# A change to a kernel

A Trainium2 kernel in raw Bass. Each change is traced through the code before it is run; then its result is given, and at the end why.

## The inputs

From the reference program:

~~~python
D_MODEL = 1024
BATCH = 1
SEQ = 512
DEPTH = 1
HEAD_DIM = 64
NA_HEADS = 8
NA_WIDTH = NA_HEADS * HEAD_DIM
NA_ROWS = 8
NA_COLS = 16
GRID_W = 64
DIL_PAIRS = ((128, 1), (512, 4), (2048, 16))
NB_GROUPS = len(DIL_PAIRS)
NB_HEADS_PER_GROUP = 4
NB_HEADS = NB_GROUPS * NB_HEADS_PER_GROUP
NB_WIDTH = NB_HEADS * HEAD_DIM
ALIBI_MAX_EXP = 8.0
LOCAL_QBLOCK = 64
D_FF = 2816
N_IN = 3 * NA_WIDTH + 3 * NB_WIDTH + 2 * D_MODEL
NORM_EPS = 1e-6
ATTN_SCALE = HEAD_DIM ** -0.5
DEPTH_2 = 2
CHUNK = 64
Q_BLOCK = 128
N_MIXERS = 4
GW = D_MODEL // N_MIXERS
HG = GW // HEAD_DIM
CG = GW // HG
DQ = HEAD_DIM // 2
RW_DECAY_RANK = 32
RW_A_RANK = 32
RW_GATE_RANK = 64
RW_GN_EPS = 64e-5
SG_CHUNK = 128
FFN_CONV = 3
ROPE_THETA = 10000.0
EPS = 1e-6
NEG_INF = -1e30
A_SIZES = [GW, GW, GW, RW_DECAY_RANK, RW_A_RANK, RW_GATE_RANK]
B_SIZES = [GW, GW, GW]
C_SIZES = [GW, GW]
D_SIZES = [GW, GW, GW, HG]
GROUP_COLS = [sum(A_SIZES), sum(B_SIZES), sum(C_SIZES), sum(D_SIZES)]
def setup_inputs(seed=0):
    out = dict(first_inputs(seed))
    for name, value in second_inputs(seed + 1).items():
        if name != "x":
            out[name + "_2"] = value
    return out
def setup_inputs(seed=0):
    import zlib
    import numpy as np
    out = dict(_drawn_inputs(seed))
    spreads = {}
    factors = {'ffn2_post_g': 3.532,
     'ada_b_2': 2.67,
     'norm1_g_2': 4.674,
     'norm2_g_2': 4.237,
     'rw_w0_2': 4.168,
     'rw_w_up_2': 4.879,
     'rw_a0_2': 8.0,
     'rw_k_k_2': 200.0,
     'rw_k_a_2': 8.0,
     'rw_ln_g_2': 64.0,
     'rw_ln_b_2': 200.0,
     'df_lam_q1_2': 43.882,
     'df_lam_k1_2': 42.815,
     'df_lam_q2_2': 8.0,
     'df_lam_k2_2': 64.0,
     'df_q_g_2': 8.0,
     'df_k_g_2': 8.0,
     'df_sub_g_2': 200.0,
     'sg_b_2': 23.163,
     'sg_ln_g_2': 35.69,
     'sg_ln_b_2': 64.0,
     'fx_q_g_2': 67.842,
     'fx_k_g_2': 65.933,
     'fx_f_b_2': 34.454,
     'ffn_conv_b_2': 22.806}
    for name, (base, spread) in spreads.items():
        noise = np.random.default_rng([zlib.crc32(name.encode()), seed]).standard_normal(out[name].shape)
        drawn = base * np.exp(spread * noise) if base else spread * noise
        out[name] = jnp.asarray(drawn.astype(out[name].dtype))
    for name, factor in factors.items():
        out[name] = (out[name] * factor).astype(out[name].dtype)
    return out
~~~

## The kernel

This version passes the check below. Parts that the changes do not touch are left out, as marked.

~~~python
from contextlib import ExitStack, contextmanager
import numpy as np
import concourse.bass as bass
from concourse import mybir
F32 = mybir.dt.float32
F32R = mybir.dt.float32r
ALU = mybir.AluOpType
ACT = mybir.ActivationFunctionType
AX = mybir.AxisListType
P = 128
T = 512
NT = T // P
D = 1024
KD = D // P
FF = 2816
KF = FF // P
HD = 64
EPS = 1e-6
NEG = -1e30
RAW = 4
HI = 4
LO = 2
PRIME = 64
AHEAD = 2
BT = 896
class Counts:
    def __init__(self, known):
        self.known, self.names, self.value = known, {}, {}
        self.scope, self.stream, self.now = "", "", 0
    def bind(self, sems):
        self.sems = sems
    def of(self, stream, i, name):
        return f"{stream}.{i}/{name}"
    def turn(self, stream, i):
        self.stream, self.now = stream, i
    @contextmanager
    def layer(self, l):
        self.scope = f"L{l}."
        yield l
        self.scope = ""
    def mark(self, sem, name):
        self.value[sem] = self.value.get(sem, PRIME) + 1
        self.names[self.scope + name] = (sem, self.value[sem])
        if self.stream:
            self.names[self.scope + self.of(self.stream, self.now, name)] = (sem, self.value[sem])
        return self.sems[sem], 1
    def done(self, name, back=0):
        if not self.known or back > self.now:
            return self.sems["pe"], PRIME
        full = self.scope + name
        if self.stream:
            turn = self.scope + self.of(self.stream, self.now - back, name)
            full = turn if turn in self.known else full
        sem, value = self.known[full if full in self.known else name]
        return self.sems[sem], value
    def mine(self, sem):
        return self.sems[sem], self.value.get(sem, PRIME)
def pack(w):
    a, b = w.shape
    return w.reshape(a // P, P, b // P, P).transpose(2, 1, 0, 3).reshape(b // P, P, a)
def by_time(x, n):
    return x[:, n * P:n * P + P]
def grid_order(x):
    return x.rearrange("p (r n c) -> p r n c", n=NT, c=16)
def block_order(x):
    return x.rearrange("p (n r c) -> p r n c", n=NT, c=16)
def by_class(x, n):
    return x.rearrange("p (i r) -> p r i", r=NT)[:, n, :]
def columns(v):
    return np.asarray(v).reshape(-1, P).T
class Stream:
    def __init__(self, name, first, passes, chunks, per_layer=0):
        self.name, self.first, self.passes, self.chunks = name, first, passes, chunks
        self.body, self.per_layer = len(chunks), per_layer
        assert passes == 1 or self.body % RAW == 0
        self.end = first + passes * self.body
    def number(self, i, j, layer):
        return i * self.body + (self.first + j) + (layer * self.per_layer if self.per_layer else 0)
    def turn(self, i, j, layer):
        return i * (self.body // RAW) + (self.first + j) // RAW + (
            layer * (self.per_layer // RAW) if self.per_layer else 0)
class Machine:
    def __init__(self, nc, ctx, m):
# ... lines 84 to 90 stand in the diff
        self.landed = [sem(f"weights_landed{s}") for s in range(RAW)]
        self.hi_made, self.lo_made = sem("weight_hi_made"), sem("weight_lo_made")
        self.chunk_done = sem("chunk_multiplied")
        self.const_landed = sem("constants_landed")
        self.x_landed, self.stored = [sem(f"x_landed{q}") for q in range(4)], sem("output_stored")
        self.c_landed = sem("c_landed")
# ... lines 97 to 112 stand in the diff
        self.top += -(-size // 32) * 32
        assert self.top <= self.nc.sbuf_usable_end, (name, self.top)
        return t
    def need(self, eng, *names):
        for name in names:
            eng.wait_ge(*self.m.done(name))
    def alias(self, name, shape, dt, offset):
        return self.nc.alloc_sbuf_tensor_at(name, shape, dt, offset=offset)
    def sp_stream(self, sp, s, arrays, layer=0, part=None, after=None, each=None, late=None):
        def one(i, j):
            arr, per, off, kt = s.chunks[j]
            slot = (s.first + j) % RAW
            sp.wait_ge(self.lo_made, s.number(i, j, layer) + (PRIME + 1 - RAW))
            index = i * per + off
            if s.per_layer:
                index = index + layer * (arrays[arr].shape[0] // 2)
            sp.dma_start(self.raw[slot][:, 0:kt * P], arrays[arr][index]).then_inc(self.landed[slot], 16)
            if after is not None and j == 3:
                after(i)
            if late is not None and j == 7:
                late(i)
            if each is not None and i == 0:
                each(j)
        if part is None:
            self.run(sp, s, one)
        elif part == "head":
            self.run(sp, s, one, 0, 1)
        else:
            self.run(sp, s, one, 1)
    def run(self, eng, s, one, first=0, after=None):
        for i in range(first, s.passes if after is None else after):
            self.m.turn(s.name, i)
            for j in range(s.body):
                one(i, j)
        self.m.turn("", 0)
    def act_hi(self, act, s, i, j, layer=0):
        slot = (s.first + j) % RAW
        act.wait_ge(self.landed[slot], s.turn(i, j, layer) * 16 + 16)
        act.wait_ge(self.chunk_done, s.number(i, j, layer) + (PRIME + 1 - HI))
        act.activation(self.whi[slot][:, :], self.raw[slot][:, :], ACT.Copy).then_inc(self.hi_made, 1)
    def pool_stream(self, pool, s, layer=0, part=None, head=0):
        def one(i, j):
            kt = s.chunks[j][3]
            slot, lo = (s.first + j) % RAW, (s.first + j) % LO
            pool.wait_ge(self.hi_made, s.number(i, j, layer) + (PRIME + 1))
            pool.wait_ge(self.chunk_done, s.number(i, j, layer) + (PRIME + 1 - LO))
            pool.tensor_tensor(self.wlo[lo][:, 0:kt * P], self.raw[slot][:, 0:kt * P],
                               self.whi[slot][:, 0:kt * P].bitcast(F32), ALU.subtract).then_inc(self.lo_made, 1)
        if part is not None:
            for j in part:
                one(0, j)
        else:
            for j in range(head, s.body):
                one(0, j)
            self.run(pool, s, one, 1)
    def chunk_ready(self, eng, s, i, j, layer=0):
        eng.wait_ge(self.chunk_done, s.number(i, j, layer) + (PRIME + 1))
    def pe_tile(self, pe, s, j, k, bank, hi, lo, first, last):
        wh, wl = self.whi[(s.first + j) % RAW], self.wlo[(s.first + j) % LO]
        b = slice(k * P, k * P + P)
        pe.matmul(bank[:, :], wh[:, b], hi[:, k, :], start=first, stop=False)
        pe.matmul(bank[:, :], wh[:, b], lo[:, k, :], start=False, stop=False)
        return pe.matmul(bank[:, :], wl[:, b], hi[:, k, :], start=False, stop=last)
    def pe_chunk(self, pe, s, i, j, bank, hi, lo, layer=0, first=True, last=True, tiles=None, order=None):
        order = range(s.chunks[j][3]) if order is None else order
        pe.wait_ge(self.lo_made, s.number(i, j, layer) + (PRIME + 1))
        for n, k in enumerate(order):
            if tiles is not None:
                for name in [tiles(k)] if isinstance(tiles(k), str) else tiles(k):
                    pe.wait_ge(*self.m.done(name))
            ins = self.pe_tile(pe, s, j, k, bank, hi, lo, first and n == 0, last and n == len(order) - 1)
        ins.then_inc(self.chunk_done, 1)
    def pe_two(self, pe, s, banks, hi, lo, layer, tiles, lag=3, sums=None):
        for k in range(KD + lag):
            if k < KD:
                if k == 0:
                    pe.wait_ge(self.lo_made, s.number(0, 0, layer) + (PRIME + 1))
                pe.wait_ge(*self.m.done(tiles(k)))
# ... lines 191 to 193 left out
            if sums is not None and k >= lag:
                self.square_sum_pe(pe, sums, self.first_squares, k - lag)
# ... lines 196 to 200 left out
    def rms_act(self, act, nm, src, ready, sq=None, landed=None):
        m, sq = self.m, self.sq if sq is None else sq
        for k in range(KD):
# ... lines 204 to 207 left out
            if k == 0:
                act.activation(self.tmp[2][:, 0:1], self.eps, ACT.Sqrt).then_inc(*m.mark("act", f"{nm}.table"))
            act.activation(sq[:, k, :], src[:, k, :], ACT.Square).then_inc(*m.mark("act", f"{nm}.sq{k}"))
        act.wait_ge(*m.done(f"{nm}.sum{KD - 1}"))
        act.activation(self.tmp[2][:, 0:P], self.bank[7][:, 0:P], ACT.Sqrt, bias=self.eps, scale=1.0 / D).then_inc(*m.mark("act", f"{nm}.std"))
    def rms_pe(self, pe, nm, sq=None):
# ... lines 214 to 236 left out
    def post_dve(self, dve, nm, gain, half, h=None, h_gain=None):
# ... lines 238 to 251 left out
    def bare_act(self, act, nm, ready, gain, landed=None, weights=None):
# ... lines 253 to 262 left out
    def bare_std_act(self, act, nm):
        m = self.m
        act.wait_ge(*m.done(f"{nm}.sum{KD - 1}"))
        act.activation(self.tmp[2][:, 0:P], self.bank[7][:, 0:P], ACT.Sqrt, bias=self.eps, scale=1.0 / D).then_inc(*m.mark("act", f"{nm}.std"))
# ... lines 267 to 270 left out
    def pre_dve(self, dve, nm, gain, source=lambda x: x, target=lambda x: x):
# ... lines 272 to 281 left out
    def pre_act(self, act, nm, source=lambda x: x, target=lambda x: x):
# ... lines 283 to 307 left out
class Unit:
    def __init__(self, queries, pieces, sums, chunks):
        self.queries, self.pieces, self.sums, self.chunks = queries, pieces, sums, chunks
        self.wide = pieces[-1].at + pieces[-1].wide
class PairAttention:
    def __init__(self, mc, nm, units, q, k, v, z, pt, turned, o_banks, evac, q_ready, v_ready, hi, lo, staged):
        self.mc, self.nm, self.units = mc, nm, units
# ... lines 315 to 323 left out
    def pe(self, pe):
        mc, m, nm, units = self.mc, self.mc.m, self.nm, self.units
# ... lines 326 to 350 left out
        def values(n):
# ... lines 352 to 365 left out
            for par in range(2):
                factor = mc.inv[:, 2 * (n % 4) + par:2 * (n % 4) + par + 1].to_broadcast([P, HD])
# ... lines 368 to 380 left out
        mc, m, nm = self.mc, self.mc.m, self.nm
# ... lines 382 to 393 left out
    def act(self, act):
        mc, m, nm = self.mc, self.mc.m, self.nm
        for n in self.steps(4):
            if n < self.count:
                w = self.units[n].wide
                for par in range(2):
# ... lines 400 to 402 left out
                    act.activation(z, z, ACT.Exp, bias=mc.negmax[:, s:s + 1], scale=-1.0,
                                   accum_out=mc.sums[:, s:s + 1]).then_inc(*m.mark("act", f"{nm}.e{n}.{par}"))
# ... lines 405 to 417 left out
    def dve(self, dve):
        mc, m, nm = self.mc, self.mc.m, self.nm
        def rows(n):
            u = self.units[n]
            for par in range(2):
# ... lines 423 to 425 left out
                for k, (first, last, table, scale) in enumerate(u.sums):
# ... lines 427 to 429 left out
                    low = mc.negmax if len(u.sums) == 1 else mc.lows
                    c = s if len(u.sums) == 1 else 2 * s + k
# ... lines 432 to 435 left out
                if len(u.sums) == 2:
                    dve.wait_ge(*m.mine("dve"))
                    dve.tensor_tensor(mc.negmax[:, s:s + 1], mc.lows[:, 2 * s:2 * s + 1], mc.lows[:, 2 * s + 1:2 * s + 2],
                                      ALU.min).then_inc(*m.mark("dve", f"{nm}.z{n}.{par}"))
        def invert(n):
# ... lines 441 to 443 left out
            dve.reciprocal(mc.inv[:, s:s + 2], mc.sums[:, s:s + 2]).then_inc(*m.mark("dve", f"{nm}.r{n}"))
# ... lines 445 to 453 left out
        mc, m, nm = self.mc, self.mc.m, self.nm
# ... lines 455 to 469 left out
class Project:
    def __init__(self, mc, stream, hi, lo, ready, put, order=lambda j, x: x, scale=lambda j: 1.0, blocks=False, tiles=None):
        self.tiles = tiles
        self.mc, self.s, self.hi, self.lo, self.ready, self.put = mc, stream, hi, lo, ready, put
        self.order, self.scale, self.blocks = order, scale, blocks
    def pe(self, pe, layer=0):
# ... lines 476 to 481 left out
        if s.passes == 1:
            if self.tiles is not None:
                self.mc.pe_two(pe, s, self.mc.bank, self.hi, self.lo, layer, self.tiles)
            for j in range(2 if self.tiles is not None else 0, s.body):
# ... lines 486 to 493 left out
        s, mc, m = self.s, self.mc, self.mc.m
# ... lines 495 to 519 left out
    def __init__(self, mc, stream, hi, lo, ready, v, groups, second=()):
        self.mc, self.s, self.hi, self.lo, self.ready, self.v, self.groups = mc, stream, hi, lo, ready, v, groups
        self.second = second
    def pe(self, pe, layer=0):
        s, mc, m = self.s, self.mc, self.mc.m
# ... lines 525 to 543 left out
        s, mc, m = self.s, self.mc, self.mc.m
# ... lines 545 to 576 left out
        s, mc, m, b = self.s, self.mc, self.mc.m, self.block
# ... lines 578 to 587 left out
        s, mc, m, b = self.s, self.mc, self.mc.m, self.block
# ... lines 589 to 598 left out
        self.mc, self.s, self.ready, self.block = mc, stream, ready, block
    def pe(self, pe, layer):
        s, mc, m = self.s, self.mc, self.mc.m
# ... lines 602 to 626 left out
        s, mc, m, v = self.s, self.mc, self.mc.m, self.block.v3
# ... lines 628 to 638 left out
        s, mc, m, v = self.s, self.mc, self.mc.m, self.block.v3
# ... lines 640 to 651 left out
        self.mc, self.nm, self.first, self.ready, self.ada = mc, nm, first, ready, ada
        self.begun = False
    def sp(self, sp, i):
        mc, m = self.mc, self.mc.m
# ... lines 656 to 662 left out
        mc, m = self.mc, self.mc.m
# ... lines 664 to 672 left out
class FeedForward:
    def __init__(self, mc, nm, first, ready, ada=(None, None), norm=None):
        self.mc, self.nm, self.ready, self.norm = mc, nm, ready, norm
# ... lines 676 to 683 left out
        self.mc.sp_stream(sp, self.up, arrays, after=lambda i: self.ada_up.sp(sp, i) if i else None, each=begin)
# ... lines 685 to 690 left out
        self.mc.sp_stream(sp, self.down, arrays, after=rows, late=late)
# ... lines 692 to 694 left out
    def pe(self, pe):
        mc, m, nm = self.mc, self.mc.m, self.nm
        tiles = lambda k: f"{self.ready}{k}"
        def up(i, j):
            pe.wait_ge(*m.done(f"{nm}.{'mul' if j % 2 else 'half'}{j // 2}", back=1))
            if i == 0 and j < 2:
                if j == 0:
                    mc.pe_two(pe, self.up, mc.bank, mc.hh, mc.hl, 0, tiles, sums=self.norm)
# ... lines 703 to 718 left out
        mc, m, nm = self.mc, self.mc.m, self.nm
# ... lines 720 to 740 left out
        mc, m, nm = self.mc, self.mc.m, self.nm
# ... lines 742 to 771 left out
class ConvFeedForward(FeedForward):
# ... lines 773 to 782 left out
    def pe(self, pe, layer):
        mc, m, nm = self.mc, self.mc.m, self.nm
        tiles = lambda k: f"{self.ready}{k}"
        def up(i, j):
            pe.wait_ge(*m.done(f"{nm}.tap0{j}", back=1))
            if i == 0 and j < 2:
                if j == 0:
                    mc.pe_two(pe, self.up, mc.bank, mc.hh, mc.hl, layer, tiles)
                return
            mc.pe_chunk(pe, self.up, i, j, mc.bank[j], mc.hh, mc.hl, layer)
        mc.run(pe, self.up, up)
        pe.wait_ge(*m.done(m.of(self.up.name, self.up.passes - 2, f"{nm}.alo1")))
        def down(i, j):
            o, part = divmod(j, 3)
            if part == 0:
                pe.wait_ge(*m.done(f"{nm}.f{o}", back=1))
            if part == 2:
                pe.wait_ge(*m.done(f"{nm}.alo1"))
            mc.pe_chunk(pe, self.down, i, j, mc.bank[o], mc.ah[:, part * 8:, :], mc.al[:, part * 8:, :],
                        layer, first=part == 0, last=part == 2)
        mc.run(pe, self.down, down)
    def act(self, act, layer):
        mc, m, nm = self.mc, self.mc.m, self.nm
        def up(i, j):
            q = j // 2
            mc.act_hi(act, self.up, i, j + AHEAD, layer)
            mc.chunk_ready(act, self.up, i, j, layer)
            act.wait_ge(*m.done(f"{nm}.mul{q}", back=1))
            act.wait_ge(*m.done(f"{nm}.silu{q}", back=1))
            act.activation(mc.tmp[j][:, :], mc.bank[j][:, :], ACT.Identity, scale=self.column("tap2", i * 4 + j), bias=self.column("conv_b", i * 4 + j)).then_inc(*m.mark("act", f"{nm}.tap2{j}"))
            if j % 2:
                act.wait_ge(*m.done(f"{nm}.tap0{j}"))
                act.wait_ge(*m.done(f"{nm}.mul{q}", back=1))
                act.activation(mc.tmp[4 + q][:, :], mc.tmp[j][:, :], ACT.Silu).then_inc(*m.mark("act", f"{nm}.silu{q}"))
                act.wait_ge(*m.done(f"{nm}.mul{q}"))
                act.activation(mc.ah[:, i * 2 + q, :], mc.tmp[6 + q][:, :], ACT.Copy).then_inc(*m.mark("act", f"{nm}.ahi{q}"))
        mc.run(act, self.up, up)
        def down(i, j):
            mc.act_hi(act, self.down, i, j + AHEAD, layer)
        mc.run(act, self.down, down)
    def dve(self, dve, layer):
        mc, m, nm = self.mc, self.mc.m, self.nm
        def up(i, j):
            q = j // 2
            t = mc.tmp[j]
            dve.wait_ge(*m.done(f"{nm}.tap2{j}"))
            for back in (1, 2):
                dve.scalar_tensor_tensor(t[:, back:T], mc.bank[j][:, 0:T - back], self.column(f"tap{2 - back}", i * 4 + j), t[:, back:T], ALU.mult, ALU.add).then_inc(*m.mark("dve", f"{nm}.tap{2 - back}{j}"))
                dve.wait_ge(*m.mine("dve"))
            if j % 2:
                dve.wait_ge(*m.done(f"{nm}.silu{q}"))
                dve.wait_ge(*m.done(f"{nm}.alo{q}", back=1))
                dve.tensor_tensor(mc.tmp[6 + q][:, :], mc.tmp[j - 1][:, :], mc.tmp[4 + q][:, :], ALU.mult).then_inc(*m.mark("dve", f"{nm}.mul{q}"))
                dve.wait_ge(*m.done(f"{nm}.ahi{q}"))
                dve.tensor_tensor(mc.al[:, i * 2 + q, :], mc.tmp[6 + q][:, :], mc.ah[:, i * 2 + q, :].bitcast(F32), ALU.subtract).then_inc(*m.mark("dve", f"{nm}.alo{q}"))
        mc.run(dve, self.up, up)
        def down(i, j):
            o, part = divmod(j, 3)
            if part == 2:
                mc.chunk_ready(dve, self.down, i, j, layer)
                xs = mc.x[:, i * 4 + o, :]
                dve.scalar_tensor_tensor(xs, mc.bank[o][:, :], self.gate(i * 4 + o), xs, ALU.mult, ALU.add).then_inc(*m.mark("dve", f"{nm}.f{o}"))
        mc.run(dve, self.down, down)
        dve.wait_ge(*m.mine("dve"))
LAYER_COLUMNS = [("norm1", 8), ("norm2", 8), ("ada_b", 48), ("mu", 7), ("w0", 2), ("a0", 2), ("k_k", 2),
                 ("k_a", 2), ("r_k", 2), ("ln_g", 2), ("ln_b", 2), ("df_k_g", 1), ("df_q_g", 1), ("sub_g", 1),
                 ("fx_k_g", 1), ("fx_q_g", 1), ("f_b", 1), ("fl_a", 1), ("fl_b", 1), ("tap0", 44), ("tap1", 44), ("tap2", 44),
                 ("conv_b", 44), ("gn_eps", 1), ("gn_none", 1), ("gn_top", 1), ("lam", 128), ("lambda_init", 1), ("one_minus_init", 1)]
LAYER_AT = {}
for _n, _w in LAYER_COLUMNS:
    LAYER_AT[_n] = sum(w for _, w in LAYER_COLUMNS[:len(LAYER_AT)])
LAYER_WIDTH = sum(w for _, w in LAYER_COLUMNS)
SHARED = [("causal", T), ("near", T), ("inv_strict16", 64), ("inv_strict16_t", 64), ("upper32", 64), ("upper64", 64),
          ("upper", 64), ("upper_eye", 64), ("eye2", 64), ("tril_t", P), ("sel32", 32), ("head_window", 38), ("exp32", P),
          ("exp64", P)]
CH = 64
class SecondBlock:
    def __init__(self, mc, ins, first, n_layer=2):
        self.mc, self.m, self.ins, self.n_layer = mc, mc.m, ins, n_layer
# ... lines 862 to 868 stand in the diff
        self.A, self.KK, self.Ld, self.Lc = (at(n, [P, 2, T], base + 2 * k) for k, n in
                                             enumerate(("a_gate", "kk", "log_decay", "log_cum")))
        self.rw_slots(at, hat, lambda nm, shape, tiles: mc.alias(nm, shape, F32, mc.places["tmp0"] + tiles * size))
        self.squares = at("squares", [P, 8, T], 32)
        self.cos, self.sin = at("cos", [P, T], 22), at("sin", [P, T], 23)
        self.F = mc.sbuf("forget_sum", [P, T])
        self.pick = mc.alias("pick", [P, 4, P], F32R, mc.places["forget_sum"])
        self.FH = mc.alias("forget_hi", [P, T], F32R, mc.places["tmp6"])
        self.FR = at("forget_rows", [P, T], 17, F32R)
        self.rows = [at(f"rows{i}", [P, 2, 2, T], base + 2 + 4 * i) for i in range(3)]
        self.probs = [mc.alias(f"probs{i}_2", [P, 2, T], F32, mc.places[n]) for i, n in enumerate(("w_lo1", "tmp4"))]
        self.OF = at("fx_out", [P, 2, T], 4)
        self.OA = mc.alias("products_and_factors", [P, 2, 2 * P], F32, mc.places["tmp7"])
        self.DO = at("df_out", [P, 2, T], base + 14)
        self.units = [(kind, p, t) for kind in ("df", "fx") for p in range(2) for t in (range(NT) if p == 0 else reversed(range(NT)))]
        self.sgw = mc.alias("sg_weights", [P, 4, P], F32, mc.places["silu_c"])
        self.sgrow = mc.alias("sg_rows", [P, 2, 256], F32, mc.places["silu_c"] + T * 4)
        self.sgb = mc.sbuf("sg_bias", [P, 2, P])
        self.lora = mc.sbuf("lora", [P, 256])
        self.bn = mc.sbuf("bn", [P, NT, 8])
        self.lc = mc.sbuf("layer_columns", [P, LAYER_WIDTH])
        self.mod = mc.sbuf("mod", [P, 48])
        self.gain = mc.sbuf("gains", [P, 16])
        self.ka1 = mc.sbuf("one_minus_ka", [P, 2])
        self.lamc = mc.sbuf("lam", [P, 16])
        self.mu1 = mc.sbuf("one_minus_mu", [P, 8])
        self.wl = mc.sbuf("decay_of_chunk", [P, 16])
        width = sum(w for _, w in SHARED)
        start = 2 * KF * size - width * 4
        start -= start % 32
        assert start >= (base + 16) * size, start / size
        self.shared = mc.alias("shared", [P, width], F32, area + start)
        self.sh, o = {}, 0
        for n, w in SHARED:
            self.sh[n] = self.shared[:, o:o + w]
            o += w
        self.sh["sel64"] = self.sh["head_window"][:, 6:38]
        self.b64, self.rot = (mc.mats[:, k * P:k * P + P] for k in (4, 6))
        per = 100
        S_ = lambda nm, f, passes, chunks: Stream(nm, f, passes, chunks, per)
        self.s_a = S_("l.pa", first, 1, [("l_fm", 18, j, KD) for j in range(18)])
        self.s_c = S_("l.pc", self.s_a.end, 1, [("l_tm", 6, j, KD) for j in range(6)])
        self.s_o = S_("l.wo", self.s_c.end, 1, [("l_wo", 8, j, KD) for j in range(8)])
        pj, v3 = self.pj, self.v3
        self.p_a = LayerProject(mc, self.s_a, lambda k: f"l1.h{k}", self)
        self.p_c = LayerTokens(mc, self.s_c, self.p_a.done(), self)
        self.ff = ConvFeedForward(mc, "l.ff", self.s_o.end, "l2.h", per, self.col,
                                  lambda k: self.mod[:, bass.ds(k + 40, 1)])
        assert self.ff.end - first == per
    def col(self, name, k=0):
        a = LAYER_AT[name] + k
        return self.lc[:, a:a + 1] if isinstance(a, int) else self.lc[:, bass.ds(a, 1)]
    def pt_(self, j, rows=slice(0, P)):
        return self.pj[rows, j, :]
    def sp_columns(self, sp, l):
        m, mc, ins = self.m, self.mc, self.ins
        if l:
            for q in range(2):
                sp.wait_ge(*m.done(f"L0.l.ff.alo{q}"))
            sp.wait_ge(*m.done("L0.l.ff.ahi1"))
        for dst, src in ((self.lc[:, :], ins["l_columns"][l]), (self.lora[:, :], ins["l_lora"][l])):
            sp.dma_start(dst, src).then_inc(mc.layer_landed, 16)
    def sp_all(self, sp):
        m, mc, ins = self.m, self.mc, self.ins
        for l in range(self.n_layer):
            def constants(j):
                if j == 3:
                    for q in range(4):
                        sp.wait_ge(*m.done(f"L0.l.ff.f{q}" if l else f"ff2.f{q}"))
                    for dst, src in ((self.shared[:, :], ins["shared"]), (self.cos[:, :], ins["cos"]), (self.sin[:, :], ins["sin"]),
                                     (self.sgw[:, :, :], ins["l_sgw"][l]), (self.sgrow[:, :, :], ins["l_sgrow"][l]),
# ... lines 940 to 952 left out
        m, mc = self.m, self.mc
# ... lines 954 to 962 left out
    def dve_all(self, dve):
        m, mc, col, pj = self.m, self.mc, self.col, self.pj
        tt, ts, stt = dve.tensor_tensor, dve.tensor_scalar, dve.scalar_tensor_tensor
        MU, AD, SU = ALU.mult, ALU.add, ALU.subtract
        for l in range(self.n_layer):
          with m.layer(l):
            dve.wait_ge(mc.layer_landed, l * 32 + 32)
            tt(self.mod[:, :], mc.mod_all[:, l * 48:l * 48 + 48], self.lc[:, LAYER_AT["ada_b"]:LAYER_AT["ada_b"] + 48], AD).then_inc(*m.mark("dve", "vector"))
            dve.wait_ge(*m.mine("dve"))
            for b in range(2):
                sc = self.mod[:, 24 * b + 8:24 * b + 16]
# ... lines 974 to 984 left out
            la = LAYER_AT["lam"]
# ... lines 986 to 994 left out
            def wo(i, j):
                mc.chunk_ready(dve, self.s_o, i, j, l)
                xs = mc.x[:, j, :]
                stt(xs, mc.bank[j % 4][:, :], self.mod[:, j + 16:j + 17], xs, MU, AD).then_inc(*m.mark("dve", f"l.wo.out{j}"))
# ... lines 999 to 1003 left out
    def rw_slots(self, at, hat, own):
# ... lines 1005 to 1009 left out
        self.X, self.vt, self.bt, self.kt = hat("kk_and_bmv", wide, 0), hat("v_tok", two, 4), hat("b_tok", two, 6), hat("k_tok", two, 8)
        self.N, self.NT, self.TM = hat("mat_N", two, 10), hat("mat_NT", two, 12), hat("mat_TM", two, 14)
# ... lines 1012 to 1015 left out
        self.GH, self.PT, self.Q = hat("g_and_h", wide, 10), at("mat_PT", two, 34), at("mat_Q", two, 36)
        self.R1, self.DW, self.S = hat("r_new", two, 14), own("decay_diag", two, 2), own("states", two, 4)
        self.Y = at("y", two, base)
    def rw_prep_dve(self, dve, j, l):
        m, mc, col = self.m, self.mc, self.col
# ... lines 1021 to 1094 left out
    def rw_prep_act(self, act, j):
        m, mc, col, pj = self.m, self.mc, self.col, self.pj
# ... lines 1097 to 1118 left out
        elif j == 13:
            act.wait_ge(*m.done("dfp.sum"))
            act.wait_ge(*m.done("rw.kkn1"))
            act.activation(mc.tmp[6][:, :], mc.bank[6][:, :], ACT.Sqrt, bias=mc.eps).then_inc(*m.mark("act", "dfp.std"))
# ... lines 1123 to 1142 left out
    def rw_prep_pe(self, pe, j, l):
        m, mc, pj, lo = self.m, self.mc, self.pj, self.lora
        mm = lambda out, a, b: pe.matmul(out, a, b, start=True, stop=True)
        cols = lambda k: slice(k * P, k * P + P)
        if j == 8:
# ... lines 1148 to 1151 left out
            for k in range(2):
                x = mm(mc.bank[6 + k][:, :], lo[0:32, cols(k)], pj[0:32, 6, :])
            x.then_inc(*m.mark("pe", "rw.lora_w"))
        elif j == 10:
            for k in range(2):
                pe.wait_ge(*m.done(f"rw.kstd{k}"))
                x = mm(mc.bank[4 + k][:, :], lo[32:64, cols(k)], pj[32:64, 6, :])
# ... lines 1159 to 1175 left out
        m, mc, pj, lo = self.m, self.mc, self.pj, self.lora
# ... lines 1177 to 1195 left out
    def v_prep_act(self, act, j):
        m, mc, pj = self.m, self.mc, self.pj
        if j == 0:
# ... lines 1199 to 1202 left out
            act.activation(pj[:, 6, :], mc.bank[4][:, :], ACT.Sqrt, bias=mc.eps).then_inc(*m.mark("act", "fxp.std"))
# ... lines 1204 to 1209 left out
    def v_prep_dve(self, dve, j):
        m, mc, col = self.m, self.mc, self.col
# ... lines 1212 to 1251 left out
        elif j == 4:
# ... lines 1253 to 1275 left out
            stt(L(15), L(10), col("gn_none"), col("gn_eps"), MU, AD).then_inc(*m.mark("dve", "df.eps"))
    def rw_pe(self, pe):
        m, mc = self.m, self.mc
# ... lines 1279 to 1382 left out
    def rw_act(self, act):
        m, mc, col = self.m, self.mc, self.col
# ... lines 1385 to 1408 left out
        act.activation(self.bn[:, :, 0:1], self.bn[:, :, 7:8], ACT.Sqrt, bias=mc.eps).then_inc(*m.mark("act", "sg.std"))
# ... lines 1410 to 1427 left out
        m, mc = self.m, self.mc
# ... lines 1429 to 1456 left out
        m, mc, col = self.m, self.mc, self.col
# ... lines 1458 to 1529 left out
    def mix_pe(self, pe):
        m, mc, pj, U = self.m, self.mc, self.pj, self.units
# ... lines 1532 to 1557 left out
        def values(n):
# ... lines 1559 to 1566 left out
            for par in range(2):
                f = mc.lows[:, 8 + n % 4 * 2 + par:9 + n % 4 * 2 + par] if kind == "df" else mc.inv[:, n % 4 * 4 + par:n % 4 * 4 + par + 1]
# ... lines 1569 to 1612 left out
    def mix_act(self, act):
        m, mc, pj, U = self.m, self.mc, self.pj, self.units
        need = lambda *names: mc.need(act, *names)
        copy = lambda dst, src, name: act.activation(dst, src, ACT.Copy).then_inc(*m.mark("act", f"mx.{name}"))
        for n in range(20):
            if n < 16:
                kind, p, t = U[n]
                for r in range(4 if kind == "df" else 2):
# ... lines 1621 to 1623 left out
                    act.activation(z, z, ACT.Exp, bias=mc.negmax[:, s:s + 1], scale=-1.0,
                                   accum_out=mc.sums[:, s:s + 1]).then_inc(*m.mark("act", f"mx.e{n}.{r}"))
# ... lines 1626 to 1658 left out
    def mix_dve(self, dve):
        m, mc, col, pj, U = self.m, self.mc, self.col, self.pj, self.units
# ... lines 1661 to 1665 left out
        for n in range(19):
            if 2 <= n < 18 and U[n - 2][0] == "df":
# ... lines 1668 to 1670 left out
                for par in range(2):
                    z, r = self.rows[i % 3], i % 4 * 2 + par
                    stt(z[:, par, 0, 0:wd], z[:, par, 1, 0:wd], mc.lows[:, r:r + 1], z[:, par, 0, 0:wd], MU, AD).then_inc(*m.mark("dve", f"mx.w{i}.{par}"))
            if 1 <= n < 17:
# ... lines 1675 to 1677 left out
                dve.reciprocal(mc.inv[:, s:s + wide], mc.sums[:, s:s + wide]).then_inc(*m.mark("dve", f"mx.r{i}"))
                if wide == 4:
                    dve.wait_ge(*m.done(f"mx.r{i}"))
                    pairs = lambda x: x[:, s:s + 4].rearrange("p (a c) -> p c a", c=2)
                    stt(mc.lows[:, i % 4 * 2:i % 4 * 2 + 2], pairs(mc.sums)[:, 0, :], self.lamc[:, 3:4], pairs(mc.inv)[:, 1, :], MU, MU).then_inc(*m.mark("dve", f"mx.ratio{i}"))
            if n < 16:
# ... lines 1684 to 1687 left out
                for r in range(4 if kind == "df" else 2):
# ... lines 1689 to 1693 left out
                    dve.tensor_tensor_reduce(self.rows[n % 3][:, par, c, 0:wd], bank[:, 0:wd], table,
                                             -(HD // 2) ** -0.5 if kind == "df" else -HD ** -0.5, 3e38, AD, ALU.min,
                                             mc.negmax[:, s:s + 1]).then_inc(*m.mark("dve", f"mx.z{n}.{r}"))
# ... lines 1697 to 1734 left out
    def mix_pool(self, pool):
        m, mc, pj, U = self.m, self.mc, self.pj, self.units
        need = lambda *names: mc.need(pool, *names)
        def lo(k, src, hi, name):
            need(hi)
            pool.tensor_tensor(mc.hl[:, k, :], src, mc.hh[:, k, :].bitcast(F32), ALU.subtract).then_inc(*m.mark("pool", name))
        factor = lambda n: mc.lows[:, 8 + n % 4 * 2:10 + n % 4 * 2]
        pairs = lambda x, n: x[:, n % 4 * 4:n % 4 * 4 + 4].rearrange("p (a c) -> p c a", c=2)
        def out(n):
            kind, p, t = U[n]
            need(f"mx.oa{n}")
            o = (self.DO if kind == "df" else self.OF)[:, p, t * P:t * P + P]
            pool.tensor_tensor(o, self.OA[:, (n + 1) % 2, 0:P], self.OA[:, (n + 1) % 2, P:2 * P], ALU.mult).then_inc(*m.mark("pool", f"mx.o{n}"))
        def fine(n):
            _, p, t = U[n]
            need(f"mx.xhi{n}")
            q = slice(t * P, t * P + P)
            pool.tensor_tensor(mc.hl[:, 6 + p, q], self.OF[:, p, q], mc.hh[:, 6 + p, q].bitcast(F32), ALU.subtract).then_inc(*m.mark("pool", f"mx.xlo{p}"))
        for n in range(20):
            if n < 8:
                need(f"mx.r{n}", *([f"mx.v{n - 4}"] if n >= 4 else []))
                pool.tensor_scalar(factor(n), pairs(mc.inv, n)[:, 0, :], self.lamc[:, 8:9], None, ALU.mult).then_inc(*m.mark("pool", f"mx.f{n}"))
            if n in (5, 7):
                k = (n - 5) // 2
                need(f"mx.mixed{k}")
                pool.tensor_tensor(pj[:, 15 + k, :], pj[:, 15 + k, :], self.OF[:, k, :], ALU.mult).then_inc(*m.mark("pool", f"mx.sg{k}"))
            if 3 <= n < 19:
                out(n - 3)
            if n in (9, 10):
                lo(4 + n - 9, pj[:, 15 + n - 9, :], f"mx.shi{n - 9}", f"mx.slo{n - 9}")
            if n >= 12:
                fine(n - 4)
    def act_all(self, act):
        m, mc, col, pj = self.m, self.mc, self.col, self.pj
        for l in range(self.n_layer):
          with m.layer(l):
            before = (lambda k: "L0." + m.of("l.ff.down", k // 4, f"l.ff.f{k % 4}")) if l else (lambda k: f"p4.x{k}")
            mc.rms_act(act, "l1", mc.x, before)
            mc.shifted_act(act, "l1", lambda k: self.gain[:, k:k + 1], lambda k: self.mod[:, k:k + 1])
            act.wait_ge(*m.done("l.mu1"))
            self.p_a.act(act, l)
            self.p_c.act(act, l)
            self.rw_act(act)
            self.mix_act(act)
            def wo(i, j):
                mc.act_hi(act, self.s_o, i, j + AHEAD, l)
            mc.run(act, self.s_o, wo)
            mc.rms_act(act, "l2", mc.x, lambda k: f"l.wo.out{k}", self.squares)
            mc.shifted_act(act, "l2", lambda k: self.gain[:, 8 + k:9 + k], lambda k: self.mod[:, 24 + k:25 + k])
            self.ff.act(act, l)
    def pe_all(self, pe):
        m, mc, pj = self.m, self.mc, self.pj
        mm = lambda out, a, b, start=True, stop=True, **kw: pe.matmul(out, a, b, start=start, stop=stop, **kw)
        for l in range(self.n_layer):
          with m.layer(l):
            mc.rms_pe(pe, "l1")
            pe.wait_ge(mc.layer_landed, l * 32 + 32)
            self.p_a.pe(pe, l)
            self.p_c.pe(pe, l)
            self.rw_pe(pe)
            self.mix_pe(pe)
            mixed = [f"mx.{n}lo{k}" for n in "ydsx" for k in range(2)]
            def wo(i, j):
                if j >= 4:
                    pe.wait_ge(*m.done(f"l.wo.out{j - 4}"))
                mc.pe_chunk(pe, self.s_o, i, j, mc.bank[j % 4], mc.hh, mc.hl, l,
                            tiles=None if j else lambda k: mixed[k], order=(4, 5, 6, 0, 1, 2, 3, 7))
            mc.run(pe, self.s_o, wo)
            mc.rms_pe(pe, "l2", self.squares)
            self.ff.pe(pe, l)
PARTS = (1, 2)
def build(nc, ins, out, known):
    m = Counts(known)
# ... lines 1808 to 1822 stand in the diff
        mc.ada = [mc.alias(f"ada{k}", [P, D], F32, mc.places[f"tmp{4 + 2 * k}"]) for k in range(2)]
# ... lines 1824 to 1831 stand in the diff
            area = mc.area
        else:
            area = mc.top
        at = lambda nm, shape, dt, tiles: mc.alias(nm, shape, dt, area + int(tiles * tile_bytes))
        assert area + 2 * KF * tile_bytes <= nc.sbuf_usable_end, area
        mc.ah = at("hidden_hi", [P, KF, T], F32R, 0)
        mc.first_squares = at("first_squares", [P, KD, T], F32, 30)
        mc.factor = second.F if second is not None else mc.sbuf("factor", [P, T])
        mc.al = at("hidden_lo", [P, KF, T], F32R, KF)
        oah, oal = at("oa_hi", [P, 4, T], F32R, 0), at("oa_lo", [P, 4, T], F32R, 4)
        ka, qa, va = at("k_a", [P, 4, T], F32, 8), at("q_a", [P, 4, T], F32, 12), at("v_a", [P, NT, 512], F32, 16)
        table_a = at("table_a", [P, 8, 896], F32, 20)
        obl, obh = at("ob_lo", [P, 6, T], F32R, 8), at("ob_hi", [P, 6, T], F32R, 17)
        qb, kb, vb = at("q_b", [P, 6, T], F32, 11), at("k_b", [P, 6, T], F32, 20), at("v_b", [P, NT, 768], F32, 26)
        own = lambda nm, shape, tile: mc.alias(nm, shape, F32, mc.places["tmp0"] + int(tile * tile_bytes))
        z_a = [own(f"rows_a{s}", [P, 2, 384], 1.5 * s) for s in range(3)]
        pt_a = own("probs_a", [P, 2, 384], 4.5)
        z_b = [own("rows_b0", [P, 2, 768], 0), own("rows_b1", [P, 2, 768], 3), at("rows_b2", [P, 2, 768], F32, 36.25)]
        pt_b = at("probs_b", [P, 2, 768], F32, 39.25)
        table_b, table_c = at("table_b", [P, NT, T], F32, 32), own("table_c", [P, 4, 256], 6)
        mh, ml = at("merged_hi", [P, KD, T], F32R, 26), at("merged_lo", [P, KD, T], F32R, 34)
        col = lambda name, k: mc.cols[:, ins["where"][name] + k:ins["where"][name] + k + 1]
        passes = KF // 2
        up = passes * 4
        ada = [Modulation(mc, n, f, ready, ins["ada"]) for n, f, ready in (
            ("ada1.", -4, "n1.h7"), ("ada2.", up - 4, "ada1.3"), ("ada3.", up, "ada2.3"),
            ("ada4.", up + 4, "n3.h7"), ("ada5.", 2 * up + 4, "ada4.3"))]
        ff1 = FeedForward(mc, "ff1", 0, "n1.h", (ada[0], (ada[1], ada[2])), "n1")
        a_kq = Stream("a.kq", ff1.end, 1, [("w_akq", 8, j, KD) for j in range(8)])
        a_v = Stream("a.v", a_kq.end, 1, [("w_av", 4, j, KD) for j in range(4)])
        b_kq = Stream("b.kq", a_v.end, 1, [("w_bkq", 12, j, KD) for j in range(12)])
        b_v = Stream("b.v", b_kq.end, 1, [("w_bv", 6, j, KD) for j in range(6)])
        gates = Stream("gate", b_v.end, KD, [("w_ga", 1, 0, KD), ("w_gb", 1, 0, KD), ("w_ba", 1, 0, 4), ("w_bb", 1, 0, 6)])
        w_out = Stream("wo", gates.end, 1, [("w_out", 8, j, KD) for j in range(8)])
        ff2 = FeedForward(mc, "ff2", w_out.end, "n3.h", (ada[3], (ada[4],)), "n3")
        turn_by = lambda j: "dve" if j % 2 else "act"
        whole = slice(0, T)
        pa_kq = Project(mc, a_kq, mc.hh, mc.hl, [],
                        lambda i, j: ((qa if j // 4 else ka)[:, j % 4, :], turn_by(j)),
                        scale=lambda j: HD ** -0.5 if j // 4 else 1.0, tiles=lambda k: f"n2.h{k}")
        pa_v = ProjectTokens(mc, a_v, mc.hh, mc.hl, pa_kq.done(), va, [(4, 0, 4, 512, 0, by_time)])
        near = []
        for p in range(4):
            for t, (c0, c1, at_) in enumerate(((0, 2, 0), (0, 3, 256), (1, 4, 256), (2, 4, 640))):
                keys, w = slice(c0 * P, c1 * P), (c1 - c0) * P
                n = len(near)
                piece = Piece(p, keys, 0, w, [n % 2 * 2, n % 2 * 2 + 1], 0)
                rows = lambda par, p=p, at_=at_, w=w: table_a[:, 2 * p + par, at_:at_ + w]
                near.append(Unit(slice(t * P, t * P + P), [piece], [(0, 0, rows, (-1.0, -1.0))],
                                 [[(c - c0, c, p * P) for c in range(c0, c1)]]))
        def near_out(n, bank):
            p, t = divmod(n, NT)
            return by_time(oah[:, p, :], t), bank[:, 0:P]
        a_att = PairAttention(mc, "aatt", near, qa, ka, va, z_a, pt_a, lambda par, i: (4 + par, i * P), [6, 7],
                              [("pt0.", "act", 4, lambda w: pt_a[:, 0, 0:w], lambda b, w: b[:, 0:w], (0,)),
                               ("pt1.", "dve", 5, lambda w: pt_a[:, 1, 0:w], lambda b, w: b[:, 0:w], (1,))],
                              pa_kq.done(), pa_v.done(), near_out, lambda n: by_time(oal[:, n // NT, :], n % NT),
                              [at(f"staged_a{k}", [P, 2 * P], F32, 34 + k) for k in range(2)])
        slot = lambda j: (j // 2) + (j % 2) * 3
        pb_kq = Project(mc, b_kq, mc.hh, mc.hl, [],
                        lambda i, j: (kb[:, slot(j), :] if j < 2 else
                                      (qb if j // 6 else kb)[:, slot(j % 6), :].rearrange("p (r i) -> p r i", r=NT), turn_by(j)),
                        order=lambda j, x: x if j < 2 else x.rearrange("p (i r) -> p r i", r=NT),
                        scale=lambda j: 1.0 if j < 6 else col("q_scale", j % 2) if j < 8 else -HD ** -0.5)
        pb_v = ProjectTokens(mc, b_v, mc.hh, mc.hl, pb_kq.done(), vb,
                             [(0, 0, 4, 512, 0, by_class), (4, 4, 6, 256, 512, by_time)])
        far = []
        for pi in range(2):
            for r in range(NT):
                own_keys = slice(r * P, r * P + P)
                pieces = [Piece(3 * pi, whole, 0, T, [0, 2], 0), Piece(3 * pi + 1, own_keys, T, P, [1, 3], 0),
# ... lines 1903 to 1911 left out
        b_att = PairAttention(mc, "batt", far, qb, kb, vb, z_b, pt_b,
# ... lines 1913 to 1920 left out
                              [at("staged_b0", [P, T], F32, 42.25), mc.alias("staged_b1", [P, T], F32, mc.places["forget_sum"])])
# ... lines 1922 to 2046 left out
        def pe_first(pe):
# ... lines 2048 to 2064 left out
            def product(i, j):
# ... lines 2066 to 2069 left out
                mc.pe_chunk(pe, w_out, i, j, mc.bank[j % 4], mh, ml, tiles=None if j else lambda k: ["gate.lo"] if k == KD - 1 else [])
# ... lines 2071 to 2076 left out
        def _(sp):
            xt = ins["x"].rearrange("(k p) t -> p k t", p=P)
            sp.dma_start(mc.cols[:, :], ins["columns"]).then_inc(mc.const_landed, 16)
# ... lines 2080 to 2154 left out
def shared_constants():
    out = {}
    inv = 1.0 / (10000.0 ** (np.arange(0, 32, 2, dtype=np.float32) / 32))
    ang = np.arange(T, dtype=np.float32)[:, None] * inv[None, :].astype(np.float32)
# ... lines 2159 to 2176 left out
def pack_moving(w):
    n = w.shape[1]
    wide = lambda x, per: x.reshape(KD // per, per, P, x.shape[1]).transpose(0, 2, 1, 3).reshape(KD // per, P, D)
    return np.concatenate([wide(w[:, 0:512], 2)] + ([wide(w[:, 512:768], 4)] if n > 512 else []))
def layout_second(a, d):
# ... lines 2182 to 2213 left out
    for l in range(2):
        c = {"norm1": columns(b("norm1_g")[l]), "norm2": columns(b("norm2_g")[l]), "ada_b": columns(b("ada_b")[l]),
             "mu": columns(b("rw_mu")[l]), "w0": columns(b("rw_w0")[l]), "a0": columns(b("rw_a0")[l]),
             "k_k": columns(b("rw_k_k")[l]), "k_a": columns(b("rw_k_a")[l]),
             "r_k": columns(b("rw_r_k")[l].reshape(-1)), "ln_g": columns(b("rw_ln_g")[l]),
             "ln_b": columns(b("rw_ln_b")[l]), "df_k_g": np.tile(b("df_k_g")[l], 4)[:, None],
# ... lines 2220 to 2224 left out
        halves = lambda v: columns(v).reshape(P, 2, KF).transpose(0, 2, 1).reshape(P, 2 * KF)
# ... lines 2226 to 2232 left out
        lam = np.concatenate([b(f"df_lam_{x}")[l] for x in ("q1", "k1", "q2", "k2")])
        c["lam"] = np.broadcast_to(lam, (P, 128))
# ... lines 2235 to 2239 left out
def layout(a):
# ... lines 2241 to 2261 left out
    cols, where, at = [], {}, 0
    for n in ("ffn1_pre_g", "ffn1_post_g", "mix_pre_g", "mix_post_g", "ffn2_pre_g", "ffn2_post_g"):
        c = columns(np.asarray(a[n])[0])
        where[n], at = at, at + c.shape[1]
        cols.append(c)
    where["q_scale"], at = at, at + 2
    cols.append(np.repeat(-HD ** -0.5 * np.exp2(8.0 * (np.arange(4) + 1) / 12).reshape(2, 2).T, HD, axis=0))
    cols.append(np.full((P, 1), EPS, np.float32))
    d["columns"] = np.concatenate(cols, 1)
# ... lines 2271 to 2282 left out
def kernel(**inputs):
# ... lines 2284 to 2287 left out
    for _ in range(2):
        nc = bacc.Bacc("TRN2", target_bir_lowering=False, num_devices=1)
        ins = {n: nc.dram_tensor(f"in_{n}", v.shape, F32, kind="ExternalInput").ap() for n, v in arrays.items()}
# ... lines 2291 to 2296 left out
~~~

## The check

Each version is built for the chip and then run in the instruction-level simulator with its race detector on. The run must end, and the outputs must be finite and agree with the reference within bounds. A version can fail by a data race, a semaphore race, a deadlock, NaN or inf, wrong values, a read of memory that it has not written, or a refusal by the build. The simulator fills memory that was never written with NaN and refuses most reads of bytes that still belong to an earlier tile. The race detector takes semaphore waits and drains, with what follows from them, as order. Queue order serves between TensorE's matmuls and transposes, except in the row-tile case below; on another engine it does not order a compute instruction's write after an earlier compute instruction's read, whatever the distance. It also counts as data races, when nothing orders them, two engines on one PSUM bank and 32-partition quadrant, reads included; two matmuls from different row tiles of one tiling mode into one bank and quadrant; and two Pool instructions in which different Q7 cores both read or both write the same 16 partitions, the cores being counted from each operand's start partition. A wait on an engine's compute instruction covers its earlier compute instructions. Most reads of SBUF or PSUM bytes last written under another tensor's name are refused, padding included.

## Change 1, to the kernel above

~~~diff
--- before.py
+++ after.py
@@ -84,7 +84,7 @@
         self.nc, self.m = nc, m
         self.base = -(-nc.sbuf_base // 32) * 32
         self.top = self.base
-        self.places = {}
+        self.places, self.early = {}, {}
         self.ctx = ctx
         sem = lambda n: ctx.enter_context(nc.semaphore(n))
         self.sems = {n: sem(n + "_done") for n in ("pe", "act", "dve", "pool")}
@@ -97,16 +97,24 @@
         self.table_landed = [sem(f"table_landed{s}") for s in range(2)]
         m.bind(self.sems)
         self.bank = [ctx.enter_context(nc.psum_tensor(f"bank{b}", [P, 512], F32)) for b in range(8)]
+        self.place_early(("layer_columns", LAYER_WIDTH), ("mod", 48), ("gains", 16), ("one_minus_ka", 2))
         self.x = self.sbuf("x", [P, KD, T])
         self.hh = self.sbuf("h_hi", [P, KD, T], F32R)
+        self.place_early(("negmax", 32), ("sums", 32), ("inv", 32), ("lows", 16), ("lam", 16))
         self.hl = self.sbuf("h_lo", [P, KD, T], F32R)
         self.raw = [self.sbuf(f"raw{s}", [P, KD * P]) for s in range(RAW)]
         self.whi = [self.sbuf(f"w_hi{s}", [P, KD * P], F32R) for s in range(HI)]
         self.wlo = [self.sbuf(f"w_lo{s}", [P, KD * P], F32R) for s in range(LO)]
         self.tmp = [self.sbuf(f"tmp{s}", [P, T]) for s in range(8)]
+        assert all(self.places[n] % 64 == 0 for n in ("h_hi", "h_lo", "raw0", "w_hi0", "w_lo0", "tmp0"))
         self.f = self.alias("f", [P, KD, T], F32, self.places["h_lo"])
         self.sq = self.alias("h_squares", [P, KD, T], F32, self.places["h_hi"])
+    def place_early(self, *columns):
+        for name, n in columns:
+            self.early[name] = self.sbuf(name, [P, n])
     def sbuf(self, name, shape, dt=F32):
+        if name in self.early:
+            return self.early[name]
         size = int(np.prod(shape[1:])) * 4
         t = self.nc.alloc_sbuf_tensor_at(name, shape, dt, offset=self.top)
         self.places[name] = self.top
@@ -862,7 +870,7 @@
         nc = mc.nc
         area, size = mc.area, T * 4
         at = lambda nm, shape, tiles, dt=F32: mc.alias(nm, shape, dt, area + int(tiles * size))
-        hat = lambda nm, shape, tiles, dt=F32: mc.alias(nm, shape, dt, mc.places["h_hi"] + int(tiles * size))
+        hat = lambda nm, shape, tiles, dt=F32: mc.alias(nm, shape, dt, mc.places["h_lo" if tiles >= KD else "h_hi"] + int(tiles % KD * size))
         self.pj = at("projected", [P, 18, T], 0)
         self.v3 = at("v3", [P, NT, 768], 18)
         base = 24
@@ -1808,15 +1816,15 @@
     with ExitStack() as ctx:
         mc = Machine(nc, ctx, m)
         ncol = ins["columns"].shape[1]
-        mc.cols = mc.sbuf("columns", [P, ncol])
         nmat = ins["matrices"].shape[1]
         mc.mats = mc.sbuf("matrices", [P, nmat])
         mc.ident, mc.ones = mc.mats[:, 0:P], mc.mats[:, P:2 * P]
-        mc.eps = mc.cols[:, ncol - 1:ncol]
         mc.negmax, mc.sums, mc.inv = (mc.sbuf(n, [P, 32]) for n in ("negmax", "sums", "inv"))
         mc.lows = mc.sbuf("lows", [P, 16])
         mc.mod_all = mc.sbuf("mod_all", [P, 96])
         mc.silu_c, mc.ada_sum = mc.sbuf("silu_c", [P, D]), mc.sbuf("ada_sum", [P, 4])
+        mc.cols = mc.sbuf("columns", [P, ncol])
+        mc.eps = mc.cols[:, ncol - 1:ncol]
         mc.layer_landed, mc.late_landed = (
             ctx.enter_context(nc.semaphore(n)) for n in ("layer_landed", "late_landed"))
         mc.ada_landed = [ctx.enter_context(nc.semaphore(f"ada_landed{k}")) for k in range(2)]
@@ -1824,8 +1832,8 @@
         tile_bytes = T * 4
         second = None
         if 2 in PARTS:
-            mc.area = mc.top + 4 * (T + 2 * P + 256 + 32 + LAYER_WIDTH + 48 + 16 + 2 + 16 + 8 + 16) + 32 * 12
-            mc.area -= mc.area % 32
+            mc.area = mc.top + 4 * (T + 2 * P + 256 + 32 + 8 + 16)
+            mc.area += -mc.area % 128 + 64
             second = SecondBlock(mc, ins, 206 if 1 in PARTS else 0)
             assert mc.top <= mc.area
             second.first_end = (206 if 1 in PARTS else 0) + 200
~~~

### Trace

1. Hunks in order.
- `self.places, self.early = {}, {}` adds a dictionary.
- The `Machine` hunk places `layer_columns`, `mod`, `gains`, `one_minus_ka` before `x`, and `negmax`, `sums`, `inv`, `lows`, `lam` between `h_hi` and `h_lo`. It asserts that six places are multiples of 64, and makes `sbuf` return an early tensor by name.
- `hat` now chooses `h_lo` for `tiles >= KD` and takes `tiles % KD`.
- `columns` moves behind `ada_sum`, and `mc.eps` with it.
- `mc.area` gets a smaller reserve and a rounding up to 64 modulo 128.
No instruction, semaphore, PSUM bank or loop changes.

2. Order of initialisation. `self.early` and `self.top = self.base` are set before the first `place_early`. `place_early` calls `self.sbuf(name, [P, n])` while the name is not yet in `early`, so the real allocation runs once and its place is recorded. The later `mc.sbuf("layer_columns", ...)` returns the same tensor, so no name is allocated twice. `build` makes a new `Machine` on each of its two rounds, so nothing carries over.

3. Are the shapes equal? Early: `LAYER_WIDTH`, 48, 16, 2; 32, 32, 32, 16, 16. Requested: `self.lc [P, LAYER_WIDTH]`, `self.mod [P, 48]`, `self.gain [P, 16]`, `self.ka1 [P, 2]`, `negmax, sums, inv [P, 32]`, `lows [P, 16]`, `self.lamc` as `"lam", [P, 16]`. All nine agree, and all are F32. `LAYER_WIDTH` is a module constant defined before `build` runs. The key `"lam"` in `LAYER_COLUMNS` is a column name inside `lc`, not an allocation, so it does not collide.

4. Offsets. The widths of `LAYER_COLUMNS` sum to 77 through `k_k`, 85 through `ln_b`, 93 through `fl_b`, 269 through `conv_b`, 272 with the three `gn_` entries, and 402 at the end. That is 1608 bytes, padded to 1632. With 192, 64 and 32 (8 bytes padded) the first group takes 1920 bytes, which is 30 × 64. The second group takes 3 × 128 + 64 + 64 = 512 bytes. `x`, `h_hi` and `h_lo` are 16384 each, and the raw, hi and lo slots are 4096 each. Hence every place in the assert equals `base` modulo 64.

5. Does the assert hold? `base` is `nc.sbuf_base` rounded to 32, and the value of `nc.sbuf_base` is not printed. If it were an odd multiple of 32 the build would stop there. The printed lines do not give it, so this stays a residual risk and cannot be taken as a finding.

6. The gap between `h_hi` and `h_lo` is 512 bytes. Which aliases assumed the two to be adjacent? `f` is 8 tiles at `h_lo` and `h_squares` is 8 tiles at `h_hi`; each fits in its own 16384 bytes. The `hat` tensors remain. `X` is at 0 (next at 4), `vt` covers 4 to 6, `bt` 6 to 8, `kt` 8 to 10, `N` 10 to 12, `NT` 12 to 14, `TM` 14 to 16; later `GH` is at 10, and `R1` 14 to 16. With `two` as two tiles and `wide` as four, `bt` ends exactly at tile 8 and `kt` begins there. Its new offset is `h_lo + 0`. `TM` gets `h_lo + 6 * 2048`, ending at 16384. `GH` gets `h_lo + 2 * 2048` and ends at tile 6 of `h_lo`. None of these crosses tile 8, and no two tensors gain an overlap they lacked: each half moves as a block. Lines 1005-1009 and 1012-1015 are left out, so the exact shapes and any further `hat` tensor are unseen.

7. Would a crossing have mattered? A crossing tensor in `h_hi` would run over `negmax` to `lam`. The printed ones stop at the border, so `negmax`, read by `bias=mc.negmax[:, s:s + 1]`, is not overwritten by them. `hh` and `hl` relations between writer and reader in the wo product go through their own names, unchanged in the bytes each name owns.

8. Other aliases on places. `own` goes from `tmp0`: `probs_a` at 4.5 tiles plus 1.5 ends at 6, `table_c` at 6 plus 2 ends at 8, and `rows_b1` at 3 plus 3 ends at 6. The eight `tmp` tiles are still contiguous. `ada0` and `ada1` take `tmp4`/`tmp5` and `tmp6`/`tmp7`. `probs0_2` takes 4096 bytes of `w_lo1`, which is 4096. `sg_weights` and `sg_rows` take 2048 each of `silu_c`, which is 4096. `products_and_factors` takes 2048 of `tmp7`. So what follows `tmp7`, now `matrices` and not `columns`, is not touched.

9. Reserve for the second block. The `sbuf` calls after `mc.area` that still allocate are `forget_sum` 2048, `sg_bias` 1024, `lora` 1024, `bn` 128, `one_minus_mu` 32 and `decay_of_chunk` 64, in total 4320 bytes, each already a multiple of 32. The new reserve is 4 × (512 + 256 + 256 + 32 + 8 + 16) = 4 × 1080 = 4320. The rounding `-mc.area % 128 + 64` only adds, 64 to 191 bytes. `assert mc.top <= mc.area` holds. `mc.factor` reuses `second.F`, so it takes none.

10. Total space is near the limit: with the seven main groups at 106496, `area` near 120 KiB and 90112 for the hidden buffers, the sum is close to 208 KiB. The comparison with the old layout decides it. Let T0 be the old top at the area line. Old area: T0 + 4 × 1564 + 384 = T0 + 6640, less at most 31. New: T0 plus 1920 plus 64 for `lam` (the other four early columns were already in T0), plus 4320, plus 64 to 191, which is T0 + 6368 to T0 + 6495. The new end is lower by at least 114 bytes, so `area + 2 * KF * tile_bytes <= nc.sbuf_usable_end` holds as it did. Moving `columns` changes no sum.

11. Alignment in the area: 64 modulo 128 is a multiple of 32 and of 4. Fractions such as 36.25 and 42.25 tiles give multiples of 512. `shared` starts at a multiple of 32 inside the area, and its assert has no `area` in it. F32 operands stay element aligned, as the Trainium skill's SBUF page asks.

12. Moved `mc.eps`: it is assigned before `SecondBlock` is made and before any engine program uses it. `columns` is still filled by the same `sp.dma_start(mc.cols[:, :], ins["columns"])`. The waits on `const_landed` and `layer_landed` are the same, and the writers of `lc`, `mod` and `lows` are the same instructions under the same names.

13. Since no instruction moved and the overlap relations between the printed tensors are kept, no new race or stale name appears. The riskiest new access is the scratch in `hat` across tile 8, closed by `bt` at 6 and `kt` at 8. The 64-byte assert and the left-out `hat` lines remain. The forecast is that the version passes.

Verdict before the run: it passes the check (chance of passing: 90 in 100).

### Result

The version passed the check. It also gave the right result on a Trainium2 chip.

## Why change 1 passed

A near version read memory that it had not written, or went out of bounds:

~~~text
RuntimeError: Attempt to read data for sbuf tensor lam_59 (id: 16) accessed memory that's potentially conflicting with
  - k_tok_103 (line 128, 
~~~

From that version to this one:

~~~diff
--- before.py
+++ after.py
@@ -871,5 +871,5 @@
         area, size = mc.area, T * 4
         at = lambda nm, shape, tiles, dt=F32: mc.alias(nm, shape, dt, area + int(tiles * size))
-        hat = lambda nm, shape, tiles, dt=F32: mc.alias(nm, shape, dt, mc.places["h_hi"] + int(tiles * size))
+        hat = lambda nm, shape, tiles, dt=F32: mc.alias(nm, shape, dt, mc.places["h_lo" if tiles >= KD else "h_hi"] + int(tiles % KD * size))
         self.pj = at("projected", [P, 18, T], 0)
         self.v3 = at("v3", [P, NT, 768], 18)
@@ -1817,13 +1817,13 @@
         mc = Machine(nc, ctx, m)
         ncol = ins["columns"].shape[1]
-        mc.cols = mc.sbuf("columns", [P, ncol])
         nmat = ins["matrices"].shape[1]
         mc.mats = mc.sbuf("matrices", [P, nmat])
         mc.ident, mc.ones = mc.mats[:, 0:P], mc.mats[:, P:2 * P]
-        mc.eps = mc.cols[:, ncol - 1:ncol]
         mc.negmax, mc.sums, mc.inv = (mc.sbuf(n, [P, 32]) for n in ("negmax", "sums", "inv"))
         mc.lows = mc.sbuf("lows", [P, 16])
         mc.mod_all = mc.sbuf("mod_all", [P, 96])
         mc.silu_c, mc.ada_sum = mc.sbuf("silu_c", [P, D]), mc.sbuf("ada_sum", [P, 4])
+        mc.cols = mc.sbuf("columns", [P, ncol])
+        mc.eps = mc.cols[:, ncol - 1:ncol]
         mc.layer_landed, mc.late_landed = (
             ctx.enter_context(nc.semaphore(n)) for n in ("layer_landed", "late_landed"))
~~~

The easiest break is the 512-byte group (`negmax`, `sums`, `inv`, `lows`, `lam`) now placed between `h_hi` and `h_lo`. The recurrent scratch tensors treat those buffers as one run of 16 tiles: `bt` at 6, `kt` at 8, up to `TM` at 14.

In the near version `hat` was still `mc.places["h_hi"] + int(tiles * size)`. For `kt`, 8 × 2048 = 16384 is exactly the end of `h_hi`, so `k_tok` began on `negmax` and covered all 512 bytes. `lam` sits at 448 to 511 of that group. The message names this pair: a read of `lam` refused because of `k_tok`. The rule that most reads of bytes last written under another tensor's name are refused is the check's own.

This version takes `mc.places["h_lo" if tiles >= KD else "h_hi"]` and `tiles % KD`, so `kt` starts at `h_lo` and `TM` ends by byte 16384 of it. No printed `hat` tensor crosses tile 8, if `two` means two tiles. In the passing kernel before the change, `h_hi` and `h_lo` were adjacent and no columns lay between them.

The other difference, moving `columns` behind `ada_sum`, is likely unrelated to the message. It alters only where `columns` and the tensors from `matrices` to `ada_sum` lie.

The trace in hindsight. The forecast was right, and step 6 decided it: `bt` ends at tile 8 and `kt` starts at `h_lo + 0`. Step 7 correctly named what a crossing would hit.

Recounted: `LAYER_WIDTH` 402, groups of 1920 and 512 bytes, reserve 4320. The 64 to 191 bytes of rounding in step 9 is a loose bound; with a top that is a multiple of 32 it is 64 to 160, so the area still ends lower.

Step 5's doubt about the unprinted `nc.sbuf_base` is settled, since the build accepted the assert. Step 6 assumed `two` and `wide` from left-out lines; the pass fits that. Step 10 leaned on the old layout fitting.

To carry over. When new buffers are placed between two that used to be adjacent, list every alias computed as an offset from the first and check those that cross its end or start at or past it, with their sizes in bytes.
